# A change to a kernel

A Trainium2 kernel in raw Bass. Each change is traced through the code before it is run; then its result is given, and at the end why.

## The inputs

From the reference program:

~~~python
D_MODEL = 1024
BATCH = 1
SEQ = 512
DEPTH = 1
DEC_BATCH = 8
DEC_SEQ = 4
PAST_LEN = 256
PAGE_SIZE = 128
PLE_DIM = 256
D_FF = 2816
GLA_HEADS = 4
GLA_DK = 64
GLA_DV = 128
GLA_RANK = 16
GLA_GATE_TEMP = 16.0
GLA_CHUNK = 64
SB_HEADS = 8
SB_DH = 64
SB_QBLOCK = 128
SB_BIAS_INIT = -8.0
EPS = 1e-6
GLA_QK_W = GLA_HEADS * GLA_DK
GLA_V_W = GLA_HEADS * GLA_DV
SB_W = SB_HEADS * SB_DH
MIX_WIDTH = GLA_V_W + SB_W
IN_SIZES = (GLA_QK_W, GLA_QK_W, GLA_V_W, GLA_V_W, GLA_RANK, SB_W, SB_W, SB_W)
IN_WIDTH = 2 * GLA_QK_W + 2 * GLA_V_W + GLA_RANK + 3 * SB_W
kernel_name = 'hymba_gla_stickbreak_macaron_decoder_step'
_drawn_inputs = setup_inputs
def setup_inputs(seed: int = 0) -> dict:
    key = jax.random.key(seed)
    ks = jax.random.split(key, 40)
    n_pages = PAST_LEN // PAGE_SIZE
    used = DEC_BATCH * n_pages
    n_pool = used + used // 4
    def nrm(k, shape, scale=1.0):
        return jax.random.normal(k, shape, jnp.float32) * scale
    def gain(k, n):
        return 1.0 + nrm(k, (DEPTH, n), 0.05)
    page_table = jax.random.permutation(ks[0], n_pool)[:used].reshape(DEC_BATCH, n_pages).astype(jnp.int32)
    return {
        'x_prompt': nrm(ks[1], (BATCH, SEQ, D_MODEL)),
        'x_sample': nrm(ks[2], (DEC_BATCH, DEC_SEQ, D_MODEL)),
        'cache_sb_k': nrm(ks[3], (DEPTH, n_pool, PAGE_SIZE, SB_HEADS, SB_DH)),
        'cache_sb_v': nrm(ks[4], (DEPTH, n_pool, PAGE_SIZE, SB_HEADS, SB_DH)),
        'state_gla': nrm(ks[5], (DEPTH, DEC_BATCH, GLA_HEADS, GLA_DK, GLA_DV)),
        'page_table': page_table,
        'p_prompt': nrm(ks[6], (DEPTH, BATCH, SEQ, PLE_DIM)),
        'p_sample': nrm(ks[7], (DEPTH, DEC_BATCH, DEC_SEQ, PLE_DIM)),
        'f1_pre': gain(ks[8], D_MODEL),
        'f1_in': nrm(ks[9], (DEPTH, D_MODEL, 2 * D_FF), D_MODEL ** -0.5),
        'f1_out': nrm(ks[10], (DEPTH, D_FF, D_MODEL), D_FF ** -0.5),
        'f1_post': gain(ks[11], D_MODEL),
        'mix_pre': gain(ks[12], D_MODEL),
        'w_in': nrm(ks[13], (DEPTH, D_MODEL, IN_WIDTH), D_MODEL ** -0.5),
        'gate_w': nrm(ks[14], (DEPTH, GLA_RANK, GLA_QK_W), GLA_RANK ** -0.5),
        'gate_b': nrm(ks[15], (DEPTH, GLA_QK_W), 0.1),
        'gla_norm': gain(ks[16], GLA_DV),
        'sb_norm': gain(ks[17], SB_DH),
        'sb_bias': SB_BIAS_INIT + nrm(ks[28], (DEPTH, SB_HEADS), 0.1),
        'w_out': nrm(ks[18], (DEPTH, MIX_WIDTH, D_MODEL), MIX_WIDTH ** -0.5),
        'mix_post': gain(ks[19], D_MODEL),
        'f2_pre': gain(ks[20], D_MODEL),
        'f2_in': nrm(ks[21], (DEPTH, D_MODEL, 2 * D_FF), D_MODEL ** -0.5),
        'f2_out': nrm(ks[22], (DEPTH, D_FF, D_MODEL), D_FF ** -0.5),
        'f2_post': gain(ks[23], D_MODEL),
        'ple_pre': gain(ks[24], D_MODEL),
        'ple_w_gate': nrm(ks[25], (DEPTH, D_MODEL, D_MODEL), D_MODEL ** -0.5),
        'ple_w_up': nrm(ks[26], (DEPTH, PLE_DIM, D_MODEL), PLE_DIM ** -0.5),
        'ple_post': gain(ks[27], D_MODEL),
    }
def setup_inputs(seed=0):
    import zlib
    import numpy as np
    out = dict(_drawn_inputs(seed))
    spreads = {}
    factors = {'gla_norm': 3.476,
     'sb_bias': 8.0,
     'f2_pre': 2.957,
     'f2_post': 4.226,
     'ple_pre': 19.1,
     'ple_post': 3.482}
    for name, (base, spread) in spreads.items():
        noise = np.random.default_rng([zlib.crc32(name.encode()), seed]).standard_normal(out[name].shape)
        drawn = base * np.exp(spread * noise) if base else spread * noise
        out[name] = __import__('jax').numpy.asarray(drawn.astype(out[name].dtype))
    for name, factor in factors.items():
        out[name] = (out[name] * factor).astype(out[name].dtype)
    return out
~~~

## The kernel

This version passes the check below. Parts that the changes do not touch are left out, as marked.

~~~python
from contextlib import ExitStack
import concourse.bass as bass
from concourse import mybir
F32 = mybir.dt.float32
F32R = mybir.dt.float32r
I32 = mybir.dt.int32
U32 = mybir.dt.uint32
ALU = mybir.AluOpType
ACT = mybir.ActivationFunctionType
P = 128
D_MODEL = 1024
SEQ = 512
DEC_BATCH = 8
DEC_SEQ = 4
N_SAMPLE = DEC_BATCH * DEC_SEQ
T = SEQ + N_SAMPLE
HALF = T // 2
KD = D_MODEL // P
D_FF = 2816
N_PAGES = 2
PLE_DIM = 256
GLA_HEADS, GLA_DK, GLA_DV, GLA_RANK = 4, 64, 128, 16
SB_HEADS, SB_DH = 8, 64
# ... lines 24 to 35 left out
GQ, GK, GG, SQ, SK, SV, GV = 0, 2, 4, 8, 12, 16, 20
REST = 20
# ... lines 38 to 60 left out
    at, w, t = {}, 0, 0
# ... lines 62 to 71 left out
        at[name] = (w, t)
# ... lines 73 to 75 left out
def flat(ap):
    return ap.rearrange("p a t -> p (a t)")
def build(nc, a, o):
    at = plan()
# ... lines 80 to 89 left out
    with ctx:
# ... lines 91 to 94 left out
        PS = ctx.enter_context(nc.psum_tensor("PS", [P, 8, 512], F32))
# ... lines 96 to 98 left out
        with nc.sbuf_tensor("w_hi", [P, 2, SLOT], F32R) as w_hi, nc.sbuf_tensor("w_lo", [P, 2, SLOT], F32R) as w_lo:
            pass
        hold_w = sb("hold_w", [P, 2, 2, SLOT])
        ident = sb("ident", [P, P])
# ... lines 103 to 106 left out
        with nc.sbuf_tensor("sum_r", [P, LEVELS, P], F32R) as sum_r:
# ... lines 108 to 110 left out
        neg_new = sb("neg_new", [N_SAMPLE, DEC_BATCH, DEC_SEQ])
# ... lines 112 to 117 left out
        bias = sb("bias", [P, SB_HEADS])
# ... lines 119 to 124 left out
        rstd = sb("rstd", [P, 2, 2, HALF])
        with nc.sbuf_tensor("work_r", [P, 2 * T], F32R) as work_r:
# ... lines 127 to 129 left out
        with nc.sbuf_tensor("p_hi", [P, 2, T], F32R) as p_hi, nc.sbuf_tensor("p_lo", [P, 2, T], F32R) as p_lo:
            pass
        with nc.sbuf_tensor("w_extra", [P, 3 * 1280], F32R) as w_extra:
            pass
        extra = sb("extra", [P, 3 * 1280])
        with nc.sbuf_tensor("a_hi", [P, KD, T], F32R) as a_hi, nc.sbuf_tensor("a_lo", [P, KD, T], F32R) as a_lo:
            pass
        with ExitStack() as s:
# ... lines 138 to 141 left out
            w_hold = sb("w_hold", [P, 768], F32, s)
        hold_a = sb("hold_a", [P, 2 * KD * T])
        with nc.sbuf_tensor("h_hi", [P, G_MAX, T], F32R) as h_hi, nc.sbuf_tensor("h_lo", [P, G_MAX, T], F32R) as h_lo:
            pass
        with nc.sbuf_tensor("proj", [P, 24, 2, HALF], F32) as proj:
            pass
        with nc.sbuf_tensor("p_raw", [P, 2, T], F32) as p_raw, nc.sbuf_tensor("e", [P, KD, 2, HALF], F32) as e:
            pass
        hold_h = sb("hold_h", [P, 2 * G_MAX * T])
        def scratch(owner, at_, shape):
            n = 1
            for s_ in shape[1:]:
                n *= s_
            v = owner[0:shape[0], at_:at_ + n]
            if len(shape) == 3:
                return v.rearrange("p (a b) -> p a b", a=shape[1])
            if len(shape) == 4:
                return v.rearrange("p (a b c) -> p a b c", a=shape[1], b=shape[2])
            return v
# ... lines 161 to 166 left out
        sb_z = [scratch(extra_flat, 1280 * n, [P, 1280]) for n in (1, 2)] + [scratch(spare[0], 0, [P, 1280])] + [
            scratch(dead, 1280 * n, [P, 1280]) for n in range(3)]
        gone = proj[:, GQ:GQ + 4].rearrange("p k a t -> p (k a t)")
        sb_s = [scratch(spare[1], 0, [P, 1280]), scratch(extra_flat, 0, [P, 1280]), scratch(gone, 0, [P, 1280])]
# ... lines 171 to 173 left out
        sp_high = [(work_r[:, 0:512], h_row[:, 1280:2048]),
                   (work_r[:, 512:1024], w_hi[:, spare_at, 1280:SLOT])]
        ones_r, tri_r, ident_r, neg_r = [sum_r[:, n, :] for n in range(4)]
# ... lines 177 to 198 stand in the diff
        m_sq_buf = [scratch(spare[0], T * n, [P, T]) for n in range(2)]
        m_new = scratch(sq_flat, 0, [P, 128])
        M_BANKS = [(0, 1), (2, 7), (2, 7), (4, 5), (0, 1), (4, 5), (0, 1), (4, 5)]
        first_slot, other_slot = at["out"][0] % 2, (at["out"][0] + 1) % 2
        att = [scratch(raw[:, p, :], KD * P, [P, 8, P]) for p in range(2)]
        la_raw = [rstd[:, 1].rearrange("p a t -> p (a t)"), scratch(extra_flat, 0, [P, T])]
        la_soft = [sum_sq[:], scratch(extra_flat, 2 * T, [P, T])]
        state = [scratch(sum_sq[:], 0, [P, N_CH, P]), scratch(la_raw[0], 0, [P, N_CH, P])]
        state_new = [scratch(hold_w[:, p, first_slot, :], KD * P, [P, DEC_BATCH, P]) for p in range(2)]
# ... lines 208 to 243 left out
        sig = {n: sem(n) for n in names}
        raw_in = [sig["raw_in0"], sig["raw_in1"]]
        psum_free = [sig["psum_free0"], sig["psum_free1"]]
# ... lines 247 to 249 left out
        T0 = {n: v[1] for n, v in at.items()}
# ... lines 251 to 288 left out
        def unit_banks(n):
            return ((0, 1), (2, 7))[n % 2]
# ... lines 291 to 293 left out
        def _(sp):
            def load(w, slot, parts, wait=True):
                if wait:
                    sp.wait_ge(sig["split_lo"], w - 1)
                for dst, src in parts:
                    sp.dma_start(dst, src).then_inc(raw_in[slot], 16)
            def up(name, g0):
                def parts(st, slot):
                    src = a[f"{name}_in"][bass.ds(g0 + st.n, 1)].rearrange("a p n -> p (a n)")
                    return [(raw[:, slot, c * 1024:(c + 1) * 1024], src[:, c * 1024:(c + 1) * 1024]) for c in range(2)]
                return parts
            def down(name, g0, g):
                def parts(st, slot):
                    src = a[f"{name}_out"][bass.ds(st.n, 1)].rearrange("a p n -> p (a n)")
# ... lines 308 to 315 left out
            def stage(name, n, parts, first=0):
                w0 = W0[name]
                steps(sp, first, n, lambda st: load(w0 + st.n, st.parity(w0), parts(st, st.parity(w0))))
            def pages():
                page_no = [sp.value_load(table[0:1, j:j + 1], min_val=0, max_val=a["cache_sb_k"].shape[0] - 1)
                           for j in range(DEC_BATCH * N_PAGES)]
                def page(dst, cache, j, landed):
                    sp.dma_start(dst, cache[bass.ds(page_no[j], 1)].rearrange("a s n -> s (a n)")).then_inc(landed, 16)
# ... lines 324 to 342 stand in the diff
                        sp.wait_ge(sig["c_full"], SB_HEADS - 1)
                    page(v_page[j], a["cache_sb_v"], j, vpage_in[j])
            for k in range(KD):
                sp.dma_start(x_flat[:, k * T:(k + 1) * T], a["x"][:, k, :]).then_inc(sig[f"x_in{k}"], 16)
            first = up("f1", 0)
            load(1, 1, first(Step(1), 1), wait=False)
            sp.dma_start(bias[:], a["bias"]).then_inc(sig["small_in"], 16)
            sp.dma_start(gate_w[:], a["gate_w"][0]).then_inc(sig["small_in"], 16)
            sp.dma_start(table[:], a["page_table"].rearrange("b n -> (b n)").unsqueeze(0)).then_inc(sig["table_in"], 16)
            stage("f1_up0", GROUPS[0], first, first=2)
            for name in ("f1", "f2"):
# ... lines 354 to 358 left out
                if name == "f1":
# ... lines 360 to 367 left out
                    sp.wait_ge(sig["table_in"], 16)
                    pages()
                    sp.wait_ge(sig["n_out"], 2)
# ... lines 371 to 374 left out
            for half in range(2):
                for k in range(0, KD, 2):
                    sp.wait_ge(sig["x_ready"], 16 * 3 + 8 * half + k + 2)
                    sp.dma_start(o[0][:, k:k + 2, half * HALF:(half + 1) * HALF],
                                 x[:, k:k + 2, half, :]).then_inc(sig["out_done"], 16)
            sp.wait_ge(sig["out_done"], 16 * KD)
            sp.wait_ge(sig["k_stored"], 16)
            sp.wait_ge(sig["v_stored"], 16)
            sp.wait_ge(sig["nat_stored"], 16)
            sp.wait_ge(sig["state_stored"], 16 * 2)
            sp.wait_ge(sig["new_stored"], 16 * 2)
        @block.tensor
        def _(pe):
            mm = nc.tensor.matmul
            def open_ticket(t, quad, use):
                pe.wait_ge(psum_free[quad], use)
# ... lines 391 to 394 left out
            def dense(quad, pair, tiles, n_k, rhs, ready=None, width=P, only=None):
                stride = tiles * width
                for k in range(n_k):
                    if ready:
                        ready(k)
                    for c in range(tiles) if only is None else (only,):
                        cols = slice(k * stride + c * width, k * stride + (c + 1) * width)
# ... lines 402 to 407 left out
            def dense_half(quad, pair, tiles, k, n_k, rhs, half, width=P):
                stride, tok = tiles * width, slice(half * HALF, (half + 1) * HALF)
                for c in range(tiles):
                    cols = slice(k * stride + c * width, k * stride + (c + 1) * width)
# ... lines 412 to 526 left out
            def embed(s_):
# ... lines 528 to 533 left out
                for k in range(2):
                    for c in range(2):
                        for n, (wt, act) in enumerate(((w_hi, p_hi), (w_hi, p_lo), (w_lo, p_hi))):
                            for half in range(2):
                                col = k * D_MODEL + (2 * s_ + c) * P
# ... lines 539 to 591 left out
            def level(g):
# ... lines 593 to 599 left out
                if li == 0:
                    q_, k_ = flat(proj[:, GQ + p]), flat(proj[:, GK + p])
                else:
                    m = number(p, li)
                    q_, k_ = q_lev[m % 2], k_lev[m % 2]
# ... lines 605 to 690 left out
            pe.wait_ge(psum_free[(t - 1) % 2], (t - 1) // 2 + 1)
            def natural_values():
                for c in range(N_CH):
                    for f in range(4):
                        last = nc.tensor.transpose(PS[:, 3 + c, f * P:(f + 1) * P],
                                                   flat(proj[:, SV + f])[:, c * P:(c + 1) * P], ident[:])
                last.then_inc(sig["psum_full"], 1)
            def natural_new():
                t = T0["natural"]
                pe.wait_ge(psum_free[t % 2], t // 2 + 1)
                for f in range(4):
                    last = nc.tensor.transpose(PS[0:N_SAMPLE, 3, f * P:(f + 1) * P], flat(proj[:, SV + f])[:, SEQ:T],
# ... lines 703 to 718 stand in the diff
                if u == 0:
                    blocks = [(j * P, j, j * P, (j + 1) * P) for j in range(4)]
                    pe.wait_ge(sig["sum_r_made"], 1)
# ... lines 722 to 725 left out
                if u == 0:
                    for hh in range(2):
                        mm(PS[:, banks_[hh], :].rearrange("p (j q) -> p j q", j=4), ident_r,
                           neg_r.unsqueeze(1).broadcast_to([P, 4, P]), start=True, stop=False)
                for col, j, q0, q1 in blocks:
                    for hh in range(2):
                        r = slice(64 * hh, 64 * hh + 64)
# ... lines 733 to 746 stand in the diff
                pe.wait_ge(sig["sp_low_ready"], h + 1)
                pe.wait_ge(sig["d_ready"], h)
                def both(out, mask, at_, n, start=False, stop=False):
                    for i, (diag, rest) in enumerate((sp_high[h % 2], parts)):
                        src = diag[:, at_:at_ + n] if at_ < 512 else rest[:, at_ - 512:at_ - 512 + n]
                        last = mm(out, mask, src, start=start and i == 0, stop=stop and i == 1)
# ... lines 753 to 762 left out
            def prompt_out(p):
# ... lines 764 to 766 left out
                for j in range(4):
                    for wide in range(2 if j < 3 else 1):
                        for hh in range(2):
                            h = 2 * p + hh
                            out, w_ = PS[64 * hh:64 * hh + 64, 3], sb_z[h % 6]
                            v_ = v_nat[:, j, h * SB_DH:(h + 1) * SB_DH]
                            if wide:
                                n = (3 - j) * P
                                last = mm(out[:, (j + 1) * P:SEQ], v_, w_[:, off[j]:off[j] + n], start=(j == 0), stop=False)
                            else:
                                last = mm(out[:, j * P:(j + 1) * P], v_, w_[:, j * P:(j + 1) * P], start=(j == 0),
                                          stop=(j in (0, 3)))
                last.then_inc(sig["o_full"], 1)
            def head_sum(i):
# ... lines 781 to 787 stand in the diff
                    pe.wait_ge(sig["d_ready"], SB_HEADS)
                elif i == 4:
                    pe.wait_ge(sig["d_ready"], SB_HEADS + 2)
                pe.wait_ge(sig["m_sq"], i + 1)
                src = m_sq_buf[i % 2]
                if i < 4:
                    for half in range(2):
                        last = mm(PS[:, M_BANKS[i][half], 0:HALF], ones[:], src[:, half * HALF:(half + 1) * HALF],
                                  start=True, stop=True)
                else:
# ... lines 798 to 806 stand in the diff
                pe.wait_ge(sig["sp_ready"], SB_HEADS + 2)
                new = slice(0, N_SAMPLE)
                mm(PS[:, 0, :], tri[:], s_past, start=True, stop=False)
                mm(PS[:, 0, 0:256], ones[:], s_past[:, 256:512], start=False, stop=False)
                mm(PS[:, 0, 0:256], ones[new, :], s_new, start=False, stop=False)
                mm(PS[:, 0, 256:512], ones[new, :], s_new, start=False, stop=True)
                mm(PS[new, 1, 0:256], tri[new, new], s_new, start=True, stop=True).then_inc(sig["c_full"], 1)
# ... lines 814 to 818 left out
            for quad in range(2):
                pe.wait_ge(psum_free[quad], (T0["merge"] + 1 - quad) // 2)
            for n in range(3, Z_STEP[0][0]):
                z_unit(n)
            for h in range(SB_HEADS):
# ... lines 824 to 834 left out
                for n in range(*Z_STEP[h]):
                    z_unit(n)
                if h == 5:
                    sample_z()
            n_pages = DEC_BATCH * N_PAGES
            pe.wait_ge(sig["w_ready"], SB_HEADS + 2)
# ... lines 841 to 847 stand in the diff
                    mm(PS[rows_, out_bank[g], :], batch_cols(w_new, 4 * g + b4), new_nat[:, 1, :], start=True, stop=False,
                       tile_position=(0, 32 * b4))
                for pg in range(N_PAGES):
                    for b4 in range(4):
                        b, rows_ = 4 * g + b4, slice(32 * b4, 32 * b4 + 32)
                        j = N_PAGES * b + pg
                        pe.wait_ge(vpage_in[j], 16)
                        last = mm(PS[rows_, out_bank[g], :], batch_cols(w_past, b, 256 * pg), v_page[j], start=False,
# ... lines 856 to 865 left out
            pe.wait_ge(psum_free[(T0["merge"] + 2) % 2], (T0["merge"] + 2) // 2 + 1)
# ... lines 867 to 875 left out
            mm(PS[:, 3, 0:128], ones64[:], m_new, start=True, stop=True).then_inc(sig["ms_sum"], 1)
            for quad in range(2):
                pe.wait_ge(psum_free[quad], (T0["out"] + 1 - quad) // 2)
# ... lines 879 to 894 left out
        def _(act):
            fn = nc.scalar.activation
            def split_into(pair, nxt, name, width):
# ... lines 898 to 900 left out
                fn(pair[0][:, 0:width], raw[:, slot, 0:width], ACT.Copy).then_inc(sig["split_hi"], 1)
# ... lines 902 to 910 left out
            def norm(j, half=None):
# ... lines 912 to 916 left out
                else:
# ... lines 918 to 920 left out
                    else:
                        fn(r[:, 0:TAIL], PS[:, 4 * quad + half, HALF:512], ACT.Ln, bias=eps[:], scale=1.0 / D_MODEL)
                        ins = fn(r[:, TAIL:HALF], PS[:, 4 * quad + 2 + half, HALF:2 * HALF - TAIL], ACT.Ln, bias=eps[:],
                                 scale=1.0 / D_MODEL)
# ... lines 925 to 947 left out
            def edge(b, name, between=None):
# ... lines 949 to 952 left out
                for half in range(2):
                    for k in range(KD):
                        act.wait_ge(sig["x_ready"], 16 * b + 8 * half + k + 1)
                        xt = x[:, k, half, :]
                        fn(a_hi[:, k, half * HALF:(half + 1) * HALF], xt, ACT.Copy,
                           scale=vec[:, c0 + k:c0 + k + 1]).then_inc(sig["a_hi_ready"], 1)
# ... lines 959 to 1037 left out
            def pair_decays(p):
# ... lines 1039 to 1041 left out
                fn(decay_last[:, p, N_CH:], cum[:, p, SEQ + DEC_SEQ - 1:T:DEC_SEQ], ACT.Exp,
                   scale=1.0 / 16).then_inc(sig["last_ready"], 1)
                act.wait_ge(sig["kl_diff"], p + 1)
                fn(kl, kl, ACT.Exp, scale=1.0 / 16).then_inc(sig["kl_exp"], 1)
            def level_exp(m):
# ... lines 1047 to 1049 left out
                fn(d_, d_, ACT.Exp, scale=1.0 / 16).then_inc(sig["lev_exp"], 1)
            def outputs(p):
                act.wait_ge(sig["sn_decayed"], p + 1)
                for hh in range(2):
                    h = 2 * p + hh
                    act.wait_ge(sig["og_full"], h + 1)
                    fn(flat(y[:, h])[:, 0:SEQ], PS[:, 2 + hh, :], ACT.Copy).then_inc(sig["og_out"], 1)
            def keys_out(p):
# ... lines 1058 to 1062 left out
                fn(kl_new[:], PS[0:N_SAMPLE, 6, 64:64 + P], ACT.Copy).then_inc(sig["klt_out"], 1)
            for n in range(REST):
                if n + 1 < REST:
                    split(Step(n), "rest", T0["rest"] + n)
                if n == 1:
                    for p in range(2):
                        act.wait_ge(sig["la_abs"], p + 1)
                        fn(la_soft[p], la_soft[p], ACT.Exp, scale=-1.0).then_inc(sig["la_log"], 1)
                        act.wait_ge(sig["la_log"], 2 * p + 1)
                        fn(la_soft[p], la_soft[p], ACT.Ln, bias=1.0).then_inc(sig["la_log"], 1)
# ... lines 1073 to 1075 left out
                elif 6 <= n <= 8:
                    r = n - 6
                    act.wait_ge(sig["gv_full"], r + 1)
                    if r < 2:
                        fn(gv_nat[:, 2 * r:2 * r + 2, :], PS[:, 6:8, :], ACT.Copy).then_inc(sig["gv_out"], 1)
                    else:
                        fn(gv_new, PS[0:N_SAMPLE, 6, :], ACT.Copy).then_inc(sig["gv_out"], 1)
                elif n in (9, 15):
                    keys_out(n // 15)
                elif n == 18:
                    for t in (T0["rest"] + 6, T0["rest"] + 7):
                        act.wait_ge(psum_free[t % 2], t // 2 + 1)
                    nc.scalar.preload_act_table(ACT.Silu)
                    fn(proj[:, GG:GG + 4], proj[:, GG:GG + 4], ACT.Silu).then_inc(sig["gg_ready"], 1)
# ... lines 1090 to 1092 left out
                if n in LEVEL_AFTER and n >= 3:
                    p, li = GLA_LEVELS[LEVEL_AFTER[n]]
                    if li and number(p, li) < 2 * LEVELS:
                        level_exp(number(p, li) + 1)
# ... lines 1097 to 1120 stand in the diff
                fn(s_, s_, ACT.Exp, scale=-1.0).then_inc(sig["e_ready"], 1)
                act.wait_ge(sig["e_ready"], n + 1)
                fn(s_, s_, ACT.Ln, bias=1.0).then_inc(sig["soft_log"], 1)
            def soft_part(h):
                act.wait_ge(sig["z_out"], PAIR_READY[h // 2])
                if h >= 3:
                    act.wait_ge(sig["c_full"], h - 2)
                fn(sb_s[h % 3], sb_z[h % 6], ACT.Abs).then_inc(sig["abs_ready"], 1)
                log_part(h, sb_s[h % 3])
            def weight(n, w_):
                act.wait_ge(sig["d_ready"], n + 1)
                fn(w_, w_, ACT.Exp).then_inc(sig["w_ready"], 1)
            pairs = SB_HEADS // 2
            def head_square(i):
# ... lines 1135 to 1139 left out
                fn(m_sq_buf[i % 2][:, 0:n], flat(y[:, i])[:, 0:n], ACT.Square).then_inc(sig["m_sq"], 1)
            def head_log(i):
# ... lines 1142 to 1145 left out
                if i < 4:
                    for half in range(2):
                        ins = fn(rstd[:, i % 2, half, :], PS[:, M_BANKS[i][half], 0:HALF], ACT.Ln, bias=eps[:],
                                 scale=1.0 / GLA_DV)
                else:
                    ins = fn(flat(rstd[:, i % 2])[:, 0:SEQ], PS[:, M_BANKS[i][0], :], ACT.Ln, bias=eps[:], scale=1.0 / SB_DH)
                ins.then_inc(psum_free[t % 2], 1)
            def head_root(i):
                t = T0["merge"] + i
                act.wait_ge(psum_free[t % 2], t // 2 + 1)
                r = flat(rstd[:, i % 2])[:, 0:T if i < 4 else SEQ]
                fn(r, r, ACT.Exp, scale=-0.5).then_inc(sig["m_norm"], 1)
            def head_high(i):
# ... lines 1159 to 1163 left out
                fn(a_hi[:, i, :], merged(i), ACT.Copy).then_inc(sig["a_hi_ready"], 1)
# ... lines 1165 to 1171 left out
            for h in range(SB_HEADS):
                if h + 2 < SB_HEADS:
                    soft_part(h + 2)
                elif h == 6:
                    log_part(SB_HEADS, s_past)
                    log_part(SB_HEADS + 1, s_new)
                    act.wait_ge(sig["o_full"], 2)
                    head_square(0)
# ... lines 1180 to 1186 stand in the diff
                elif h == 6:
                    act.wait_ge(sig["state_stored"], 16 * 2)
                    head_log(0)
                    head_log(1)
# ... lines 1191 to 1213 left out
            fn(m_new, PS[:, 3, 0:128], ACT.Ln, bias=eps[:], scale=1.0 / SB_DH).then_inc(sig["ms_free"], 1)
            act.wait_ge(sig["ms_free"], 1)
            fn(m_new, m_new, ACT.Exp, scale=-0.5).then_inc(sig["ms_norm"], 1)
# ... lines 1217 to 1220 left out
            def out_body(st, t, quad, use):
                full(act, t)
                fn(y[:, 2 * st.c:2 * st.c + 2].rearrange("p k a t -> p (k a) t"), banks(quad, 0, 4),
                   ACT.Copy).then_inc(psum_free[quad], 1)
                act.wait_ge(psum_free[quad], use + 1)
                for c in range(2):
                    square(3, 2 * st.c + c, flat(y[:, 2 * st.c + c]))
            for n in range(3):
                t, quad, use = ticket(Step(n), "out")
                if n == 0:
# ... lines 1231 to 1233 left out
                    fn(p_hi[:], p_raw[:], ACT.Copy).then_inc(sig["p_hi_ready"], 1)
# ... lines 1235 to 1283 left out
        def _(dve):
# ... lines 1285 to 1315 left out
            def edge_add(b, half, k):
# ... lines 1317 to 1321 left out
                ins = v.tensor_tensor(sum_sq[:, tok], y[:, 0, half, :] if k == 1 else sum_sq[:, tok], y[:, k, half, :],
# ... lines 1323 to 1439 left out
            for half in range(2):
# ... lines 1441 to 1443 left out
                for c in range(2):
                    ins = v.scalar_tensor_tensor(proj[:, GQ + c, half, :], half_bank(quad, c, half), GLA_DK ** -0.5,
# ... lines 1446 to 1510 left out
            def level_q(m):
# ... lines 1512 to 1519 left out
                ins = v.tensor_tensor(upper(q_lev[m % 2]), upper(gq[p]), upper(decay[m % 2]), ALU.mult)
                ins.then_inc(sig["lev_q"], 1)
            def level_scores(g):
                p, li = GLA_LEVELS[g]
                dve.wait_ge(sig["lev_full"], g + 1)
                src = PS[:, 2:4, :].rearrange("p a (c t) -> p (a c) t", t=P)
# ... lines 1526 to 1555 left out
            def sample_states(p, part):
                dve.wait_ge(sig["sn_full"], 4 * p + part + 1)
                dve.wait_ge(sig["sn_decayed"], p + 1)
                for hh in range(2):
                    r = slice(64 * hh, 64 * hh + 64)
                    src = PS[r, 7, :].rearrange("p (b h v) -> p b h v", b=2, h=2)[:, :, hh, :]
                    st_ = state_new[p][r, 2 * part:2 * part + 2, :]
                    ins = v.tensor_tensor(st_, src, st_, ALU.add)
                ins.then_inc(sig["sn_out"], 1)
            def sample_outs(p):
                dve.wait_ge(sig["on_full"], p + 1)
                dve.wait_ge(sig["sn_decayed"], p + 1)
                src = PS[:, 6, 0:64].rearrange("p (b h t) -> p h b t", h=2, t=DEC_SEQ)
# ... lines 1569 to 1571 left out
            for n in range(REST):
# ... lines 1573 to 1608 left out
                v.tensor_tensor(proj[:, REST_TILE[n]], banks(quad, 0, 2), rstd[:, 0], ALU.mult).then_inc(psum_free[quad], 1)
# ... lines 1610 to 1616 left out
            v.tensor_copy(v_nat[:], PS[:, 3:7, :]).then_inc(psum_free[t % 2], 1)
            t = T0["natural"] + 1
            full(dve, t)
            v.tensor_copy(new_nat[:, 1], PS[0:N_SAMPLE, 3, :]).then_inc(psum_free[t % 2], 1)
            def softplus(n, z_, s_):
                dve.wait_ge(sig["soft_log"], n + 1)
                v.scalar_tensor_tensor(s_, z_, 0.0, s_, ALU.max, ALU.add).then_inc(sig["sp_ready"], 1)
# ... lines 1624 to 1630 left out
            def low(n):
                dve.wait_ge(sig["sp_high_ready"], n + 1)
                for high_, first, end in zip(sp_high[n % 2], (0, 512), (512, 1280)):
                    ins = v.tensor_tensor(sp_low[n % 3][:, first:end], sb_s[n % 3][:, first:end], high_.bitcast(F32),
                                          ALU.subtract)
                ins.then_inc(sig["sp_low_ready"], 1)
            def exponents(h):
                z_ = sb_z[h % 6]
# ... lines 1639 to 1641 left out
                                z_[:, 512:1280].rearrange("p (a n) -> p a n", a=2), PS[:, 5:7, 0:384],
                                ALU.subtract).then_inc(sig["d_ready"], 1)
            def pair_out(p):
                dve.wait_ge(sig["o_full"], p + 1)
# ... lines 1646 to 1664 stand in the diff
            softplus(0, sb_z[0], sb_s[0])
            high(0)
            low(0)
            softplus(1, sb_z[1], sb_s[1])
# ... lines 1669 to 1711 left out
            v.tensor_tensor(w_past, z_past, PS[:, 0, :], ALU.subtract).then_inc(sig["d_ready"], 1)
            v.tensor_tensor(w_new, z_new, PS[new, 1, 0:256], ALU.subtract).then_inc(sig["d_ready"], 1)
# ... lines 1714 to 1741 left out
            for half in range(2):
# ... lines 1743 to 1748 left out
                for c, dst in enumerate((gs, us)):
                    ins = v.tensor_tensor(dst[:, half, :], half_bank(quad, c, half), rstd[:, 0, half, :], ALU.mult)
# ... lines 1751 to 1768 left out
            for n in range(3):
# ... lines 1770 to 1772 left out
                if n == 0:
# ... lines 1774 to 1776 left out
                    for c in range(2):
                        ins = v.tensor_tensor(work_half[:, c, 0, :], half_bank(quad, c, 0), rstd[:, 0, 0, :], ALU.mult)
# ... lines 1779 to 1783 left out
                for c in range(2):
                    if n == 0:
                        ins = v.tensor_tensor(work_half[:, c, 1, :], half_bank(quad, c, 1), rstd[:, 0, 1, :], ALU.mult)
                    else:
                        ins = v.tensor_tensor(work[:, c, :].rearrange("p (a t) -> p a t", a=2), banks(quad, 2 * c, 2),
# ... lines 1789 to 1795 left out
            def gate_logits_half(half):
# ... lines 1797 to 1801 left out
                for c in range(2):
                    ins = v.tensor_tensor(work_half[:, c, half, :], half_bank(quad, c, half), rstd[:, 0, half, :], ALU.mult)
# ... lines 1804 to 1830 left out
        def _(pool):
            g = nc.gpsimd
            made = [0]
            def then(ins):
                ins.then_inc(sig["pool_step"], 1)
                made[0] += 1
                pool.wait_ge(sig["pool_step"], made[0])
# ... lines 1838 to 1896 left out
            pool.sem_inc(sig["masks_made"], 1)
# ... lines 1898 to 1927 left out
                    pool.dma_start(new_out[0], state_new[0]).then_inc(sig["new_stored"], 16)
            pool.wait_ge(sig["state_ready"], 2 * N_CH)
            pool.dma_start(state_out[1], state[1][:, N_CH - 1, :]).then_inc(sig["state_stored"], 16)
# ... lines 1931 to 1936 stand in the diff
            then(g.memset(q_block, 0.0))
            for hh in range(2):
                r = slice(64 * hh, 64 * hh + 64)
# ... lines 1940 to 1952 stand in the diff
            pool.dma_start(o[3][0, 0].rearrange("(c p) h d -> p c (h d)", p=P), v_nat[:]).then_inc(sig["v_stored"], 16)
            t = T0["natural"] + 1
            pool.wait_ge(psum_free[t % 2], t // 2 + 1)
# ... lines 1956 to 1964 left out
def kernel(**inputs):
# ... lines 1966 to 1976 left out
    data = {"x": columns(i["x_prompt"], i["x_sample"]), "p": columns(i["p_prompt"], i["p_sample"])}
# ... lines 1978 to 1995 left out
        data[n] = i[n]
    nc = bacc.Bacc("TRN2", target_bir_lowering=False, num_devices=1)
    arrays, ins = {}, {}
    for name, v in data.items():
        v = np.ascontiguousarray(v)
        arrays[f"in_{name}"] = v
        ins[name] = nc.dram_tensor(f"in_{name}", v.shape, mybir.dt.from_np(v.dtype), kind="ExternalInput").ap()
# ... lines 2003 to 2011 left out
~~~

## The check

Each version is built for the chip and then run in the instruction-level simulator with its race detector on. The run must end, and the outputs must be finite and agree with the reference within bounds. A version can fail by a data race, a semaphore race, a deadlock, NaN or inf, wrong values, a read of memory that it has not written, or a refusal by the build. The simulator fills memory that was never written with NaN and refuses most reads of bytes that still belong to an earlier tile. The race detector takes semaphore waits and drains, with what follows from them, as order. Queue order serves between TensorE's matmuls and transposes, except in the row-tile case below; on another engine it does not order a compute instruction's write after an earlier compute instruction's read, whatever the distance. It also counts as data races, when nothing orders them, two engines on one PSUM bank and 32-partition quadrant, reads included; two matmuls from different row tiles of one tiling mode into one bank and quadrant; and two Pool instructions in which different Q7 cores both read or both write the same 16 partitions, the cores being counted from each operand's start partition. A wait on an engine's compute instruction covers its earlier compute instructions. Most reads of SBUF or PSUM bytes last written under another tensor's name are refused, padding included.

## Change 1, to the kernel above

~~~diff
--- before.py
+++ after.py
@@ -177,22 +177,25 @@
         x_flat = x[:].rearrange("p k a t -> p (k a t)")
         y_flat = y[:].rearrange("p k a t -> p (k a t)")
         sq_flat = sq[:].rearrange("p a t -> p (a t)")
-        Z_UNITS = [(0, 0, None), (0, 1, None), (0, 2, 0), (1, 0, None), (1, 1, 1), (1, 2, 2), (2, 0, None),
-                   (None, None, 3), (2, 1, None), (2, 2, 4), (3, 0, None), (3, 1, None), (3, 2, 5),
-                   (None, None, 6), (None, None, 7)]
-        Z_STEP = [(6, 8), (8, 10), (10, 11), (11, 13), (13, 14), (14, 15), (15, 15), (15, 15)]
-        BATCH_UNIT = {b: n for n, (p, u, b) in enumerate(Z_UNITS) if b is not None}
-        PAIR_READY = {p: n + 1 for n, (p, u, b) in enumerate(Z_UNITS) if u == 2}
+        Z_UNITS = [(0, 0, None), (0, 1, None), (0, 2, (0, 0)), (1, 0, None), (1, 1, (0, 1)), (1, 2, None), (2, 0, None),
+                   (2, 1, None), (2, 2, (1, 0)), (3, 0, None), (3, 1, (1, 1)), (3, 2, None)]
+        TURN = len(Z_UNITS)
+        Z_STEP = [(6, 7), (7, 9), (9, 10), (10, 12), (12, 13), (13, 13), (13, 13), (13, 13)]
+        PAGE_UNIT = {r: n for n, (p, u, r) in enumerate(Z_UNITS) if r is not None}
+        PAIR_READY = {p: n + 1 for n, (p, u, r) in enumerate(Z_UNITS) if u == 2}
+        PAGE_ORDER = [N_PAGES * b + pg for g in range(2) for pg in range(N_PAGES) for b in range(4 * g, 4 * g + 4)]
         raw_free = raw[:, at["out"][0] % 2, :]
         k_slot = [k_nat[:, c] for c in range(N_CH)] + [k_pages[:, c, :] for c in range(4)]
         v_page = k_slot + [raw_free[:, c * 512:(c + 1) * 512] for c in range(4)] + [spare[1][:, c * 512:(c + 1) * 512] for c in range(4)]
         q_block = scratch(sq_flat, 0, [P, 4, DEC_BATCH, 8])
-        bias_cols = scratch(sq_flat, 256, [P, DEC_BATCH, 4, 8])
-        neg_cols = scratch(sq_flat, 512, [N_SAMPLE, DEC_BATCH, 4, 8])
+        bias_cols = scratch(sq_flat, 256, [P, 2, 4, 32])
+        neg_cols = scratch(sq_flat, 512, [N_SAMPLE, 2, 4, 32])
         z_new = scratch(sq_flat, 768, [N_SAMPLE, 256])
         z_past = scratch(dead, 3840, [P, 512])
         s_past = scratch(gone, 0, [P, 512])
         s_new = scratch(gone, 512, [N_SAMPLE, 256])
+        q_pad = [scratch(w_hold[:], 256 * p, [P, 2, P]) for p in range(3)] + [
+            scratch(rstd[:, 0].rearrange("p a t -> p (a t)"), 0, [P, 2, P])]
         w_past = w_hold[:, 0:512]
         w_new = w_hold[0:N_SAMPLE, 512:768]
         o_wide = scratch(dead, 0, [P, 2, 512])
@@ -324,19 +327,19 @@
                 def key_page(j):
                     page(k_slot[j % 8], a["cache_sb_k"], j, page_in[j % 8])
                 full(sp, T0["rest"] + REST - 1)
-                for j in range(8):
+                for j in PAGE_ORDER[:8]:
                     key_page(j)
                 sp.wait_ge(sig["og_full"], GLA_HEADS)
                 sp.wait_ge(sig["new_stored"], 16 * 2)
                 for n in range(2):
                     w = W0["out"] + n
                     load(w, w % 2, out_parts(Step(n), w % 2), wait=False)
-                for j in range(8, DEC_BATCH * N_PAGES):
-                    sp.wait_ge(sig["z_full"], BATCH_UNIT[(j - 8) // N_PAGES] + 1)
+                for j in PAGE_ORDER[8:]:
+                    sp.wait_ge(sig["z_full"], PAGE_UNIT[0, j % N_PAGES] + 1)
                     key_page(j)
                 for j in range(DEC_BATCH * N_PAGES):
                     if j == 0:
-                        sp.wait_ge(sig["z_full"], len(Z_UNITS))
+                        sp.wait_ge(sig["z_full"], PAGE_UNIT[1, N_PAGES - 1] + 1)
                     elif j == 8:
                         sp.wait_ge(sig["split_lo"], W0["out"] + 1)
                     elif j == 12:
@@ -703,16 +706,16 @@
                                                ident[:])
                 last.then_inc(sig["psum_full"], 1)
             def z_unit(n):
-                p, u, b = Z_UNITS[n]
                 banks_ = unit_banks(n)
                 if n >= 2:
                     pe.wait_ge(sig["z_out"], n - 1)
-                if p is not None:
+                if n == TURN:
+                    last = pages_turned(banks_[0])
+                else:
+                    p, u, r = Z_UNITS[n]
                     last = prompt_z(p, u, banks_)
-                if b is not None:
-                    if b == 0:
-                        pe.wait_ge(sig["setup_new"], 1)
-                    last = page_z(b, PS[:, banks_[0], 384:448])
+                    if r is not None:
+                        last = page_z(*r, banks_[0])
                 last.then_inc(sig["z_full"], 1)
             def prompt_z(p, u, banks_):
                 k_, q_ = flat(proj[:, SK + p]), flat(proj[:, SQ + p])
@@ -733,14 +736,20 @@
                         last = mm(PS[:, banks_[hh], col:col + q1 - q0], k_[r, j * P:(j + 1) * P], q_[r, q0:q1],
                                   start=u > 0, stop=u > 0 or j == 3)
                 return last
-            def page_z(b, out):
-                for pg in range(N_PAGES):
-                    j = N_PAGES * b + pg
+            def page_z(g, pg, bank):
+                pe.wait_ge(sig["setup_new"], 1)
+                for b4 in range(4):
+                    j = N_PAGES * (4 * g + b4) + pg
                     pe.wait_ge(page_in[j % 8], 16 * (j // 8 + 1))
                     for p in range(4):
-                        col = pg * 32 + p * 8
-                        last = mm(out[:, col:col + 8], k_slot[j % 8][:, p * P:(p + 1) * P], q_block[:, p, b, :],
-                                  start=True, stop=True)
+                        last = mm(PS[32 * p:32 * p + 32, bank, 384:512], q_pad[p][:, g, 32 * b4:32 * b4 + 32],
+                                  k_slot[j % 8][:, p * P:(p + 1) * P], start=(b4 == 0), stop=(b4 == 3),
+                                  tile_position=(0, 32 * p))
+                return last
+            def pages_turned(bank):
+                for n in range(4):
+                    cols_ = slice(n * P, (n + 1) * P)
+                    last = nc.tensor.transpose(PS[:, bank, cols_], z_past[:, cols_], ident[:])
                 return last
             def prompt_sums(h):
                 parts = [sp_low[h % 3][:, a_:b_] for a_, b_ in ((0, 512), (512, 1280))]
@@ -781,7 +790,7 @@
                 t = T0["merge"] + i
                 open_t(t)
                 if i == 0:
-                    pe.wait_ge(sig["z_out"], len(Z_UNITS))
+                    pe.wait_ge(sig["zs_out"], 1)
                 elif i == 2:
                     pe.wait_ge(psum_free[(t - 1) % 2], (t - 1) // 2 + 1)
                 elif i == 3:
@@ -798,9 +807,12 @@
                     last = mm(PS[:, M_BANKS[i][0], :], ones64[:], src[:, 0:SEQ], start=True, stop=True)
                 last.then_inc(sig["psum_full"], 1)
             def sample_z():
+                pe.wait_ge(sig["setup_new"], 2)
+                pe.wait_ge(sig["z_out"], TURN)
                 for p in range(4):
-                    last = mm(PS[0:N_SAMPLE, 7, 0:256].rearrange("p (b k n) -> p k b n", b=DEC_BATCH, k=4)[:, p],
-                              flat(proj[:, SK + p])[:, SEQ:T], q_block[:, p], start=True, stop=True)
+                    last = mm(PS[0:N_SAMPLE, 7, 0:256].rearrange("p (g k n b) -> p k g n b", g=2, k=4, b=4)[:, p],
+                              flat(proj[:, SK + p])[:, SEQ:T], q_block[:, p].rearrange("p (g b) n -> p g n b", g=2),
+                              start=True, stop=True)
                 last.then_inc(sig["zs_full"], 1)
             def sample_sums():
                 pe.wait_ge(psum_free[T0["merge"] % 2], T0["merge"] // 2 + 1)
@@ -841,7 +853,8 @@
             pe.wait_ge(sig["zs_out"], 2)
             out_bank = (2, 7)
             def batch_cols(w_, b, first=0):
-                return w_[:, first + 32 * b:first + 32 * b + 32]
+                c = first + P * (b // 4)
+                return w_[:, c + b % 4:c + P:4]
             def sample_values(g):
                 for b4 in range(4):
                     rows_ = slice(32 * b4, 32 * b4 + 32)
@@ -1097,24 +1110,22 @@
                 if n == 9:
                     pair_decays(1)
             outputs(1)
-            def page_logits(b, src):
-                return fn(z_past.rearrange("p (g b n) -> p g b n", g=N_PAGES, b=DEC_BATCH)[:, :, b, :],
-                          src.rearrange("p (g n) -> p g n", g=N_PAGES), ACT.Copy)
             act.wait_ge(sig["small_in"], 32)
             def logits(n):
-                p, u, b = Z_UNITS[n]
+                p, u, r = Z_UNITS[n]
                 banks_ = unit_banks(n)
                 act.wait_ge(sig["z_full"], n + 1)
                 if u == 0 and p >= 3:
                     act.wait_ge(sig["o_full"], p - 2)
-                if p is not None:
-                    first, width = ((0, 512), (512, 384), (896, 384))[u]
-                    for hh in range(2):
-                        h = 2 * p + hh
-                        ins = fn(sb_z[h % 6][:, first:first + width], PS[:, banks_[hh], 0:width], ACT.Identity,
-                                 bias=bias[:, h:h + 1], scale=SB_DH ** -0.5)
-                if b is not None:
-                    ins = page_logits(b, PS[:, banks_[0], 384:448])
+                first, width = ((0, 512), (512, 384), (896, 384))[u]
+                for hh in range(2):
+                    h = 2 * p + hh
+                    ins = fn(sb_z[h % 6][:, first:first + width], PS[:, banks_[hh], 0:width], ACT.Identity,
+                             bias=bias[:, h:h + 1], scale=SB_DH ** -0.5)
+                if r is not None:
+                    g, pg = r
+                    c = 256 * pg + P * g
+                    ins = fn(z_past[:, c:c + P], PS[:, banks_[0], 384:512], ACT.Copy)
                 ins.then_inc(sig["z_out"], 1)
             def log_part(n, s_):
                 act.wait_ge(sig["abs_ready"], n + 1)
@@ -1180,7 +1191,8 @@
                     head_square(1)
                 weight(h, sb_z[h % 6])
                 for n in range(*Z_STEP[h]):
-                    logits(n)
+                    if n < TURN:
+                        logits(n)
                 if h == 5:
                     act.wait_ge(sig["psum_full"], T0["merge"])
                     split(Step(-1), "out", None)
@@ -1646,19 +1658,19 @@
                 v.tensor_copy(flat(y[:, 4 + p])[:, 0:SEQ], PS[:, 3, :]).then_inc(sig["o_out"], 1)
             pairs = SB_HEADS // 2
             new = slice(0, N_SAMPLE)
-            cols = bias_cols.rearrange("p a b c -> p (a b c)")
+            cols = bias_cols.rearrange("p g k n -> p (g k n)")
             def sample_logits():
-                dve.wait_ge(sig["setup_new"], 1)
-                dve.wait_ge(sig["zs_full"], 1)
-                dve.wait_ge(sig["z_out"], len(Z_UNITS))
+                dve.wait_ge(sig["setup_new"], 2)
+                dve.wait_ge(sig["z_full"], TURN + 1)
                 v.scalar_tensor_tensor(z_past.rearrange("p (a n) -> p a n", a=2),
-                                       z_past.rearrange("p (a n) -> p a n", a=2), SB_DH ** -0.5,
+                                       PS[:, unit_banks(TURN)[0], :].rearrange("p (a n) -> p a n", a=2), SB_DH ** -0.5,
                                        cols.unsqueeze(1).broadcast_to([P, 2, 256]), ALU.mult,
                                        ALU.add).then_inc(sig["zs_out"], 1)
+                dve.wait_ge(sig["zs_full"], 1)
                 v.scalar_tensor_tensor(z_new, PS[new, 7, 0:256], SB_DH ** -0.5, cols[new, :], ALU.mult,
                                        ALU.add).then_inc(sig["zs_out"], 1)
                 dve.wait_ge(sig["zs_out"], 2)
-                v.tensor_tensor(z_new, z_new, neg_cols.rearrange("p a b c -> p (a b c)"), ALU.add).then_inc(sig["z_masked"], 1)
+                v.tensor_tensor(z_new, z_new, neg_cols.rearrange("p g k n -> p (g k n)"), ALU.add).then_inc(sig["z_masked"], 1)
                 v.scalar_tensor_tensor(s_past, z_past, -1.0, z_past, ALU.mult, ALU.max).then_inc(sig["abs_ready"], 1)
                 dve.wait_ge(sig["z_masked"], 1)
                 v.scalar_tensor_tensor(s_new, z_new, -1.0, z_new, ALU.mult, ALU.max).then_inc(sig["abs_ready"], 1)
@@ -1931,6 +1943,20 @@
             for t in (T0["rest"] + 14, T0["rest"] + 15):
                 pool.wait_ge(psum_free[t % 2], t // 2 + 1)
             pool.dma_start(o[2], proj[:, SK:SK + 4].rearrange("p k a t -> p k (a t)")).then_inc(sig["k_stored"], 16)
+            t = T0["rest"] + REST - 1
+            pool.wait_ge(psum_free[t % 2], t // 2 + 1)
+            then(g.memset(w_hold[:], 0.0))
+            then(g.memset(q_pad[3], 0.0))
+            w_pads = w_hold[:].rearrange("p (k g b h t c) -> p k g b h t c", k=3, g=2, b=4, h=2, t=DEC_SEQ)
+            r_pads = q_pad[3].rearrange("p g (b h t c) -> p g b h t c", b=4, h=2, t=DEC_SEQ)
+            for hh in range(2):
+                r = slice(64 * hh, 64 * hh + 64)
+                q_ = proj[r, SQ:SQ + 4].rearrange("p k a t -> p k (a t)")[:, :, SEQ:T].rearrange(
+                    "p k (g b t) -> p k g b t", g=2, b=4)
+                for b4 in range(4):
+                    then(g.tensor_copy(w_pads[r][:, :, :, b4, hh, :, b4], q_[:, 0:3, :, b4, :]))
+                    then(g.tensor_copy(r_pads[r][:, :, b4, hh, :, b4], q_[:, 3, :, b4, :]))
+            pool.sem_inc(sig["setup_new"], 1)
             pool.wait_ge(sig["sn_out"], 8)
             pool.dma_start(new_out[1], state_new[1]).then_inc(sig["new_stored"], 16)
             pool.wait_ge(sig["og_full"], GLA_HEADS)
@@ -1940,13 +1966,14 @@
                 q_ = proj[r, SQ:SQ + 4].rearrange("p k a t -> p k (a t)")[:, :, SEQ:T].rearrange(
                     "p k (b t) -> p k b t", t=DEC_SEQ)
                 then(g.tensor_copy(q_block[r].rearrange("p k b (h t) -> p k b h t", h=2)[:, :, :, hh], q_))
-                then(g.tensor_copy(neg_cols.rearrange("p b k (h t) -> p b k h t", h=2)[:, :, :, hh],
-                                   neg_new[:].unsqueeze(2).broadcast_to([N_SAMPLE, DEC_BATCH, 4, DEC_SEQ])))
+                for n in range(2):
+                    then(g.tensor_copy(neg_cols[:, n].rearrange("p k (h t b) -> p k h t b", h=2, b=4)[:, :, hh],
+                                       neg_new[:, 4 * n:4 * n + 4].rearrange("p b t -> p t b").unsqueeze(1).broadcast_to(
+                                           [N_SAMPLE, 4, DEC_SEQ, 4])))
             pool.wait_ge(sig["small_in"], 32)
             for p in range(4):
-                then(g.tensor_copy(bias_cols[:, :, p].rearrange("p b (h t) -> p b h t", h=2),
-                                   bias[:, 2 * p:2 * p + 2].unsqueeze(1).unsqueeze(3).broadcast_to(
-                                       [P, DEC_BATCH, 2, DEC_SEQ])))
+                then(g.tensor_copy(bias_cols[:, :, p].rearrange("p g (h n) -> p g h n", h=2),
+                                   bias[:, 2 * p:2 * p + 2].unsqueeze(1).unsqueeze(3).broadcast_to([P, 2, 2, 4 * DEC_SEQ])))
             pool.sem_inc(sig["setup_new"], 1)
             t = T0["natural"]
             pool.wait_ge(psum_free[t % 2], t // 2 + 1)
~~~

### Trace

1. The diff, in order.
 - Tables: `Z_UNITS` has 12 entries, four carrying a (group, page); `TURN` = 12; `Z_STEP` has new values; `PAGE_UNIT`, `PAGE_ORDER` are new; `bias_cols` and `neg_cols` are reordered to (g, k, n); `q_pad` lies in `w_hold` and `rstd[:, 0]`.
 - SP: key pages follow `PAGE_ORDER`, and the `z_full` thresholds change.
 - PE: `z_unit`, `page_z` (column tiles), `pages_turned`, `head_sum(0)` on `zs_out`, `sample_z` waits and order, strided `batch_cols`.
 - ACT: `logits` copies [128, 128] into `z_past`, and skips unit 12.
 - DVE: `sample_logits` reads bank 0 and its waits change.
 - Pool: pads are built, with an extra `setup_new` increment; `neg_cols` and `bias_cols` copies are reshaped.

2. Does the new `page_z` contract the right axis? The old call used `k_slot[:, p*P:(p+1)*P]` as stationary against `q_block[:, p, b, :]`, so slot partitions are features and columns are tokens. Now the stationary is `q_pad[p][:, g, 32*b4:32*b4+32]` [128, 32] and the page is moving [128, 128]. The output is [32, 128 tokens] at partitions 32p. Shapes agree.

3. Do four batches sharing one quadrant mix? `w_pads` splits 768 as 3·2·4·2·4·4 over (k g b h t c), and only `c == b4` is filled in block b4. Row 16h+4t+b4 is non-zero for batch b4 alone, the rest being the memset's zeros. Summing b4 = 0..3 with start at 0 and stop at 3 places each batch in its own rows. The Trainium skill's PSUM page says first-matmul clearing is per bank and 32-partition quadrant, so the four interleaved groups p = 0..3 do not clear one another. The prompt groups in columns 0:384 are already closed when the clear happens (u > 0 uses start and stop together), and data is not cleared.

4. Columns. The r units are (0,2), (1,1), (2,2), (3,1): each has width 384, leaving 384:512 free. Units 2, 4, 8, 10 are even, so the bank is 0. ACT stores at 256·pg + 128·g: 0 for (0,0), 256 for (0,1), 128 for (1,0), 384 for (1,1). All 512 columns on all 128 partitions of `z_past` are written before the turn.

5. After the turn, column 256pg + 128g + 32k + 4n + b holds tokens on partitions. `bias_cols` [P, 2, 4, 32] with "(h n)" matches. `neg_cols` copies [32, 4, 4, 4] as (k, t, b) from `neg_new` transposed to (t, b): match. `sample_z` writes "(g k n b)" from `q_block` viewed (g n b): match. `batch_cols` for b = 7, first = 256 takes 256+128+3 to 512 step 4: 32 columns in (k n) order, as before. First trip b = 0 takes 0, 4, …, 124. Layout closes.

6. Who writes the pad bytes, and when? `w_hold` shares bytes with `a_lo`, which the rest matmuls read. Pool waits `psum_free[t % 2]` at `t // 2 + 1` for the last rest ticket; DVE increments it on the product that reads `rstd[:, 0]`, after the last rest matmul. So both old readers are finished, and `proj` SQ is written. The pads are written and read as `w_hold` and `rstd`. Widths: 3·256 = 768; 256 of 544 in `rstd[:, 0]`; `la_raw[0]` and `state[1]` are in `rstd[:, 1]`. Whether unprinted lines use these bytes meanwhile cannot be told.

7. Pool order: the copies on partitions 64–127 start at 64 and the memsets at 0, so cores differ over the same partitions. Each is wrapped in `then`, which waits `pool_step`. Copy shapes [64, 3, 2, 4] and [64, 2, 4] match their sources. All operands are SBUF.

8. Does `setup_new` race? Pool increments it twice itself, after completed steps: 1 means pads, 2 means `q_block` and columns. `page_z` needs 1; `sample_z` and `sample_logits` need 2. Increments are monotone from one engine.

9. Pages: `PAGE_ORDER[:8]` = 0, 2, 4, 6, 1, 3, 5, 7; then 8, 10, 12, 14, 9, 11, 13, 15. Page 8 enters slot 0 after `z_full` ≥ 3 (unit 2 read 0, 2, 4, 6). Page 9 enters slot 1 after 5 (unit 4). `page_in` thresholds 16 and 32 per slot hold. Value pages wait 11, after unit 10, the last key reader. All reuse is ordered.

10. Deadlock in the steps? `PAIR_READY` is 3, 6, 9, 12. ACT has done units 0–5 before h = 0, 6 at h = 0, 7–8 at 1, 9 at 2, 10–11 at 3; `soft_part(4)` at h = 2 needs 9 and `soft_part(6)` at h = 4 needs 12, both met. PE unit 11 (h = 3) needs `z_out` 10, from ACT at h = 2, including `o_full` 1 for unit (3,0); the old unit 12 sat at the same h under the same condition. Unit 12 (h = 4) needs 11, from ACT at h = 3. SP needs `new_stored`, which Pool issues after the pads; the pads wait only on the rest stage.

11. Turn hazards. `z_out` ≥ 11 covers ACT's unit 10: `z_past` is complete and bank 0 free. DVE waits `z_full` 13 before overwriting `z_past` and reading bank 0; it has one PSUM input. `sample_z` waits `z_out` 12, so bank 7 from unit 11 is free.

12. Could dropping `z_out` 15 expose a bank? `head_sum(0)` writes banks 0 and 1 after `zs_out` 1, hence after DVE's bank 0 read and, through unit 12's wait, after ACT's unit 10. `head_sum(1)` writes 2 and 7: its `m_sq` comes from ACT after `log_part(SB_HEADS + 1, s_new)`, which needs `abs_ready` 10, after `zs_out` 2. So DVE's bank 7 read is finished.

13. Could the same dropped wait expose `s_past`, which shares `gone` with `sb_s[2]` of head 5? DVE `softplus(5)` waits ACT's `soft_log`; `low(5)` feeds `sp_low_ready` 6, waited on by PE in `prompt_sums(5)`, and `sample_z` follows at h = 5. DVE waits `zs_full` before `zs_out` 2, then writes `s_past`. That order closes if `prompt_sums(5)` is issued by step 5, whose call line is left out.

14. Pad reuse: `w_past` is written long after `z_full` 13; `head_log(0)` writes `rstd[:, 0]` after `head_sum(0)`, which follows every `page_z` on PE.

15. Forecast: no printed line yields a fault. The riskiest access is the pad build in `w_hold` and `rstd[:, 0]`; `pool.wait_ge(psum_free[t % 2], t // 2 + 1)` for the last rest ticket closes it. Residual doubt lies in unprinted users of those bytes. A pass is expected.

Verdict before the run: it passes the check (chance of passing: 77 in 100).

### Result

The version passed the check. It also gave the right result on a Trainium2 chip.

## Why change 1 passed

A near version failed with a data race:

~~~text
RaceCondition: Serialization hazard (Pool instruction with Q7 core 0 writing SBUF partitions 64-79 then Pool instruction with Q7 core 4 writing SBUF partitions 64-79): the earlier instruction is Pool instruction #114 and engine Pool is only synchronized with Pool instructions through #98 when the current instruction issues; two Q7 cores both reading, or both writing, the same 16 SBUF partitions at the same time can corrupt data and hang the Pool engine (seen on trn2 hardware). Make the Pool engine wait for the earlier instruction's completion before it issues the current one.
Earlier instruction:
[cut]
~~~

From that version to this one:

~~~diff
--- before.py
+++ after.py
@@ -1955,7 +1955,7 @@
                     "p k (g b t) -> p k g b t", g=2, b=4)
                 for b4 in range(4):
-                    g.tensor_copy(w_pads[r][:, :, :, b4, hh, :, b4], q_[:, 0:3, :, b4, :])
-                    ins = g.tensor_copy(r_pads[r][:, :, b4, hh, :, b4], q_[:, 3, :, b4, :])
-            ins.then_inc(sig["setup_new"], 1)
+                    then(g.tensor_copy(w_pads[r][:, :, :, b4, hh, :, b4], q_[:, 0:3, :, b4, :]))
+                    then(g.tensor_copy(r_pads[r][:, :, b4, hh, :, b4], q_[:, 3, :, b4, :]))
+            pool.sem_inc(sig["setup_new"], 1)
             pool.wait_ge(sig["sn_out"], 8)
             pool.dma_start(new_out[1], state_new[1]).then_inc(sig["new_stored"], 16)
~~~

The easiest place to break was the sixteen pad copies on Pool. With `hh = 1` the operands start at partition 64, so Q7 core 0 writes 64-79. The memset that follows, `then(g.memset(q_block, 0.0))`, spans 128 partitions from 0, so core 4 writes 64-79. The bytes are different but the partitions are the same.

The near version left the copies bare and put one `ins.then_inc(sig["setup_new"], 1)` on the last. That tells PE and never makes Pool wait. Its message names core 0 and then core 4 on 64-79, with Pool synchronized only through #98 when #114 is outstanding. The gap of 16 equals 2 × 4 × 2 copies, so the pair is likely the last `r_pads` copy and the `q_block` memset; the message is cut before it names them. The waits between on `sn_out` and `og_full` come from other engines and do not cover the copies.

Here `then(...)` puts `pool.wait_ge(sig["pool_step"], made[0])` after every copy, and `pool.sem_inc(sig["setup_new"], 1)` follows completed work. The deciding rule is the check's and the message's: two different Q7 cores both reading, or both writing, the same 16 partitions need a completion wait or an explicit drain between the two instructions. The Trainium skill's GPSIMD page agrees that consecutive Pool instructions are no barrier between cores.

The trace in hindsight. The forecast was right. Step 7 decided it: copies start at 64, memsets at 0, "so cores differ over the same partitions", and each is "wrapped in `then`", which is exactly what the near version lacked. 

Step 6 left other users of the `w_hold` and `rstd[:, 0]` bytes to unprinted lines, step 10 took ACT's units 0 to 5 before the loop from lines left out, and step 13 rested on the unprinted call of `prompt_sums(5)`. The simulator's pass settles these doubts for its race and deadlock checks; the right result on the chip is one further run, not a proof of the order.

To carry over. When Pool copies on a partition half starting at 64 are added near Pool instructions spanning all partitions from 0, check that Pool itself waits for each copy's completion before the next such instruction. An increment that only another engine waits on does not by itself do this.
